# A change to a kernel

A Trainium2 kernel in raw Bass. Each change is traced through the code before it is run; then its result is given, and at the end why.

## The inputs

From the reference program:

~~~python
D_MODEL = 1024
BATCH = 1
SEQ = 256
DEPTH = 1
HEAD_DIM = 64
N_BRANCHES = 4
BRANCH_WIDTH = D_MODEL // 4
A_HEADS = BRANCH_WIDTH // HEAD_DIM
A_PATTERNS = ((128, 1), (512, 4), (2048, 16))
A_BLOCK = 128
B_HEADS = BRANCH_WIDTH // HEAD_DIM
B_LATENT = D_MODEL // 16
IDX_HEADS = 8
IDX_DIM = 32
TOPK_MAX = 256
TOPK_DIV = 4
Q_BLOCK = 128
C_HEADS = 4
C_KEY_DIM = 32
C_VAL_DIM = BRANCH_WIDTH // C_HEADS
C_GATE_RANK = 16
C_GATE_TAU = 16.0
C_CHUNK = 64
D_HEADS = 4
D_HEAD_SIZE = BRANCH_WIDTH // D_HEADS
D_DECAY_RANK = 16
D_ICLR_RANK = 16
D_GATE_RANK = 32
D_GN_EPS = 64e-5
D_IN_WIDTH = 3 * BRANCH_WIDTH + D_DECAY_RANK + D_ICLR_RANK + D_GATE_RANK
RPB_BUCKETS = 32
RPB_MAX_DIST = 2048
RPB_HEADS = A_HEADS + B_HEADS
MOE_GROUPS = 4
MOE_PER_GROUP = 8
MOE_EXPERTS = MOE_GROUPS * MOE_PER_GROUP
MOE_TOPK = 2
MOE_HIDDEN = 256
DN_ALPHA = (2 * DEPTH) ** 0.25
DN_BETA = (8 * DEPTH) ** -0.25
LN_EPS = 1e-5
IN_WIDTH = sum(w for _, w in IN_SPLITS)
DEPTH_2 = 2
GRID_W = 64
def setup_inputs(seed=0):
    out = dict(first_inputs(seed))
    for name, value in second_inputs(seed + 1).items():
        if name != "x":
            out[name + "_2"] = value
    return out
def setup_inputs(seed=0):
    import zlib
    import numpy as np
    out = dict(_drawn_inputs(seed))
    spreads = {}
    factors = {'b_kv_gain': 5.534,
     'c_a_up': 2.863,
     'c_norm_gain': 4.887,
     'd_w2': 4.626,
     'd_a0': 6.289,
     'd_k_k': 8.0,
     'd_k_a': 4.491,
     'd_gn_w': 6.473,
     'd_gn_b': 8.0,
     'ln_b': 3.063,
     'router_g_bias': 8.0,
     'router_e_bias': 7.97,
     'ctx_2': 5.646,
     'l0_q_gain_2': 8.0,
     'l0_k_gain_2': 8.0,
     'l0_rpb_2': 8.0,
     'l0_ln1_b_2': 2.796,
     'l0_conv_b_2': 8.0,
     'l0_ln2_b_2': 2.796,
     'l1_cq_gain_2': 8.0,
     'l1_ckv_gain_2': 8.0,
     'l1_w_uq_2': 5.625,
     'l1_ln1_b_2': 2.926,
     'l1_conv_b_2': 36.273,
     'l1_ln2_b_2': 2.868}
    for name, (base, spread) in spreads.items():
        noise = np.random.default_rng([zlib.crc32(name.encode()), seed]).standard_normal(out[name].shape)
        drawn = base * np.exp(spread * noise) if base else spread * noise
        out[name] = __import__('jax').numpy.asarray(drawn.astype(out[name].dtype))
    for name, factor in factors.items():
        out[name] = (out[name] * factor).astype(out[name].dtype)
    return out
~~~

## The kernel

This version passes the check below. Parts that the changes do not touch are left out, as marked.

~~~python
import math
from contextlib import ExitStack
import numpy as np
import concourse.bass as bass
from concourse import mybir
F32 = mybir.dt.float32
F32R = mybir.dt.float32r
ALU = mybir.AluOpType
ACT = mybir.ActivationFunctionType
AX = mybir.AxisListType
P = 128
D = 1024
KC = D // P
S = 256
NBANK = 8
RING = 6
# ... lines 17 to 23 stand in the diff
TAKEN = -3e38
ALPHA1 = 2.0 ** 0.25
ALPHA2 = 4.0 ** 0.25
EXPERTS = 32
# ... lines 28 to 30 left out
CH = 64
NCH = S // CH
# ... lines 33 to 45 left out
def stream_plan():
    order = [("in", 26), ("ada0", ADA // 128), ("ada1", ADA // 128), ("merge", 40), ("out", 8)]
    order += [("moe", 6 * EXPERTS)]
    order += [("l0in", 18), ("l0out", 8), ("l0upA", 24), ("l0downA", HF), ("l0upB", 20), ("l0downB", HF)]
    order += [("l1in", 9), ("l1uq", 12), ("l1ukv", 4), ("l1out", 8), ("l1upA", 24), ("l1downA", HF), ("l1upB", 20),
              ("l1downB", HF)]
    first, at = {}, 0
    for name, n in order:
# ... lines 54 to 60 stand in the diff
    for e in range(EXPERTS):
        tiles += [("gate", e), ("up", e)]
        if e:
            tiles.append(("down", e - 1))
    return tiles + [("down", EXPERTS - 1)]
# ... lines 66 to 86 left out
def build(nc, wall, consts, params, xin, ctxin, rpb_pad, out, upto=99):
    first, n_tiles, stage_tiles = stream_plan()
    split_order = [first[st] + n for st in SPLIT for n in range(stage_tiles[st])]
# ... lines 90 to 95 stand in the diff
        return t
    with ExitStack() as ctx:
# ... lines 98 to 102 left out
        def sem(name):
            if name not in sems:
                sems[name] = ctx.enter_context(nc.semaphore(name))
            return sems[name]
        ring = sb("ring", [P, RING, TILE])
        w_hi = sb("w_hi", [P, SPLIT_RING, TILE], F32R)
        w_lo = sb("w_lo", [P, SPLIT_RING, TILE], F32R)
        con = sb("con", [P, NCONST])
        par = sb("par", [P, NPARAM])
        XC = sb("XC", [P, KC, 2 * S])
        BIG = sb("BIG", [P, 3 * 4096])
        BIGR = as_f32r("BIG_f32r", 3 * 4096)
        MOD = sb("MOD", [P, 2, 48, 2])
        SC1 = sb("SC1", [P, 2, 2, 8, 2])
# ... lines 117 to 122 left out
        def c_(name):
            o, n = CONST[name]
            return con[:, o:o + n]
# ... lines 126 to 145 left out
        HB = BIG[:, 8192:12288]
# ... lines 147 to 202 left out
        def ln_bufs(n):
            z = Z[:, 0:KC * n].rearrange("p (k t) -> p k t", k=KC)
            sq = SQ[:, 0:KC * n].rearrange("p (k t) -> p k t", k=KC)
            return z, sq
# ... lines 207 to 216 left out
        def in_split(n):
            return [BIGR[:, o:o + KC * n].rearrange("p (k t) -> p k t", k=KC) for o in (8192, 4096)]
# ... lines 219 to 221 left out
        Q0 = a2.take(5, 512)
        qb = a2.take(4, 512)
        kb = a2.take(4, 512)
# ... lines 225 to 238 stand in the diff
        u_raw = aF.take(2, 512)
        gp = aF.take(2, 2, S + 2)
# ... lines 241 to 256 left out
        bank_ready = [sem(f"bank_ready{b}") for b in range(NBANK)]
        bank_free = [sem(f"bank_free{b}") for b in range(NBANK)]
        w_ready = [sem(f"weights_in_slot{s}") for s in range(RING)]
        w_free = sem("ring_slots_freed")
        w_high = sem("weight_high_parts")
        w_split = sem("weight_tiles_split")
        w_used = sem("split_tiles_used")
# ... lines 264 to 308 left out
        def nth(which):
            return KC * "abcdef".index(which)
# ... lines 311 to 313 left out
        def add(*names):
            plan.extend(names)
# ... lines 316 to 334 left out
            add(("gt", m, 0), ("gt", m, 1), ("br", m, 0), ("br", m, 1))
        add(*[("out1", m) for m in range(KC)], ("mean", "a"), ("var", "a"))
# ... lines 337 to 344 stand in the diff
            for j in chunks:
                add(("l0g", j), ("l0v", j))
            add(*[("l0down", half, m) for m in range(KC)])
        add(("mean", "d"), ("var", "d"))
        add(*[("l1in", m) for m in range(9)], "cqms", "ckvms1")
# ... lines 350 to 359 left out
        job, at, uses = {}, 0, [0] * NBANK
# ... lines 361 to 371 left out
        def bank(eng, name):
            b, use = job[name]
            eng.wait_ge(bank_ready[b], use)
            return ps[b]
        def evacuated(eng, name):
            b, use = job[name]
            eng.wait_ge(bank_free[b], use)
        def frees(ins, name):
            ins.then_inc(bank_free[job[name][0]], 1)
# ... lines 381 to 384 left out
        def _(sp):
            for t in range(RING):
                if t == 1:
                    sp.wait_ge(sem("x_in"), 16)
                sp.dma_start(ring[:, t, :], wall[t]).then_inc(w_ready[t], 16)
            t = RING
            while t < n_tiles:
# ... lines 392 to 396 left out
                if rounds > 1:
                    with sp.Fori(0, rounds) as r:
                        for q in range(RING):
                            sp.wait_ge(freed, r * RING + (place[old] + q + 1))
                            sp.dma_start(ring[:, (t + q) % RING, :], wall[r * RING + (t + q)])\
                                .then_inc(w_ready[(t + q) % RING], 16)
                    t += rounds * RING
                while t < end:
                    sp.wait_ge(freed, place[t - RING] + 1)
                    sp.dma_start(ring[:, t % RING, :], wall[t]).then_inc(w_ready[t % RING], 16)
# ... lines 407 to 412 left out
        def _(gp_):
# ... lines 414 to 435 left out
            gp_.dma_start(scr_gate, gateT[0:EXPERTS, :]).then_inc(sem("gate_rows"), 16)
            gp_.wait_ge(sem("gate_rows"), 16)
            gp_.dma_start(gate_bc, bass.AP(scr_gate.tensor, 0, [[0, P], [S, EXPERTS], [1, S]])).then_inc(sem("gate_bc"), 16)
            gp_.wait_ge(sem("na_rows"), 16)
            gp_.wait_ge(sem("moe_hidden"), EXPERTS)
# ... lines 441 to 448 left out
        def _(pe):
            state = {"tile": None, "held": 1, "pending": None, "at": 0}
            def open_(name):
                b, use = job[name]
                while plan[state["at"]] in ("MOE", "UKV"):
                    state["at"] += 1
                assert plan[state["at"]] == name, (plan[state["at"]], name)
                state["at"] += 1
                if use > 1:
                    pe.wait_ge(bank_free[b], use - 1)
                return ps[b]
            def mm(o, lhsT, rhs, start=True, stop=True, done=None, **kw):
                ins = nc.tensor.matmul(o, lhsT, rhs, start=start, stop=stop, **kw)
                note(ins, done)
            def note(ins, done):
                if done is not None:
                    ins.then_inc(bank_ready[job[done][0]], 1)
                elif state["pending"] is not None:
                    ins.then_inc(*state["pending"])
                    state["pending"] = None
            def tile(stage, n):
                t = first[stage] + n
                if t != state["tile"]:
                    if state["tile"] is not None:
                        assert t == state["tile"] + 1, (stage, n, state)
                        free = w_used if state["tile"] in split_at else w_free
                        more = 0
                        if state["pending"] is not None:
                            assert state["pending"][0] is free
                            more = state["pending"][1]
                        state["pending"] = (free, state["held"] + more)
                        state["held"] = 1
                    if t in split_at:
                        pe.wait_ge(w_split, split_at[t] + 1)
                    else:
                        pe.wait_ge(w_ready[t % RING], 16 * (t // RING + 1))
                    state["tile"] = t
                if t in split_at:
                    return w_hi[:, split_at[t] % SPLIT_RING, :], w_lo[:, split_at[t] % SPLIT_RING, :]
                return ring[:, t % RING, :]
            def hold(stage, n0, n):
                ws = [tile(stage, n0)]
                for q in range(1, n):
                    t = first[stage] + n0 + q
                    pe.wait_ge(w_ready[t % RING], 16 * (t // RING + 1))
# ... lines 494 to 508 stand in the diff
                    split_product(o, w, (n0 + k) % BLOCKS, x[0][:, k, :], x[1][:, k, :], k == 0, k == nk - 1,
                                  bank_ready[job[name][0]] if k == nk - 1 else None)
            def wblk(stage, n):
                return tile(stage, n // BLOCKS)[:, (n % BLOCKS) * P:(n % BLOCKS + 1) * P]
            def linear(name, stage, n0, nk, x, o=None, done=True):
                b = open_(name) if o is None else o
                for k in range(nk):
                    mm(b, wblk(stage, n0 + k), x(k), k == 0, k == nk - 1, name if done and k == nk - 1 else None)
# ... lines 517 to 519 left out
            def attention(st, specs, before, ukv=None):
                for item in att_order(st, len(specs)):
# ... lines 522 to 528 left out
                    _, what, i = item
# ... lines 530 to 541 left out
                    else:
# ... lines 543 to 545 left out
                        for t in range(nk // P):
                            mm(b[r0:r0 + 64, 0:P], s["v"][t], PT[:, i % NP, t, :], t == 0, t == nk // P - 1,
                               item if t == nk // P - 1 else None)
            def norm_sums(which, n):
                z, sq = ln_bufs(n)
                for what, src in (("mean", z), ("var", sq)):
                    b = open_((what, which))
                    for k in range(KC):
                        pe.wait_ge(sem(f"{what}_in"), nth(which) + k + 1)
                        mm(b[:, 0:n], c_("ones"), src[:, k, :], k == 0, k == KC - 1,
                           (what, which) if k == KC - 1 else None)
            pe.wait_ge(sem("x_in"), 16)
            for n, name in enumerate(IN_BLOCKS):
# ... lines 559 to 577 left out
            for t in range(2):
                mm(b[:, t * 256:(t + 1) * 256], F["ckv"][0:64, 0, t * P:(t + 1) * P], p_("w_uv")[0:64, :],
                   done="vb" if t else None)
            for i in range(2):
                for q in range(4):
                    b = open_(("ix", i, q))
                    r = slice(32 * q, 32 * q + 32)
                    for m in range(2):
                        mm(b[:, m * S:(m + 1) * S], F["iq"][r, m, i * P:(i + 1) * P], F["ik"][r, 0, :],
                           done=("ix", i, q) if m else None)
            pe.wait_ge(sem("small_act"), 4)
            for name, r0, k in (("dw", R_W, 16), ("da", R_A, 16), ("dg", R_G, 32)):
                b = open_(name)
                for m in range(2):
                    mm(b[:, m * S:(m + 1) * S], p_("lora")[r0:r0 + k, m * P:(m + 1) * P], small_act[r0:r0 + k, :],
                       done=name if m else None)
# ... lines 594 to 615 left out
            for h in range(4):
                b = open_(("catt", h))
                r = slice(32 * h, 32 * h + 32)
                for c in range(NCH):
                    o = b[64 * (c % 2):64 * (c % 2) + 64, (c // 2) * CH:(c // 2 + 1) * CH]
                    mm(o, C["ki"][r, c * CH:(c + 1) * CH], C["qd"][r, c * CH:(c + 1) * CH],
                       done=("catt", h) if c == NCH - 1 else None, tile_position=(32 * h, 64 * (c % 2)))
# ... lines 623 to 690 left out
            for c in range(NCH):
                def per_pair(what, terms):
                    for p in range(2):
                        b = open_((what, c, p))
                        r = slice(64 * p, 64 * p + 64)
                        for m in range(2):
                            ts = terms(r, m)
# ... lines 698 to 700 left out
                cs = slice(c * CH, (c + 1) * CH)
# ... lines 702 to 744 left out
            pe.wait_ge(sem("ln_out"), KC)
# ... lines 746 to 752 left out
            for t in range(2):
                pe.wait_ge(sem("gate_ready"), t + 1)
                transpose(b[0:EXPERTS, t * P:(t + 1) * P], rt[:, t, 11, :], ident, "gateT" if t else None)
# ... lines 756 to 759 left out
            for bb in range(4):
# ... lines 761 to 769 stand in the diff
                    for m in range(2):
                        n = base + 2 * part + m
                        w = split_tile(n, r)
                        if n == 0:
                            state["pending"] = (w_free, 1)
                        for k in range(KC):
                            split_product(b[:, m * S:(m + 1) * S], w, k, mx_hi[:, k, :], mx_lo[:, k, :],
                                          k == 0, k == KC - 1,
                                          sem("moe_gate" if part == 0 else "moe_up") if m == 1 and k == KC - 1 else None)
            def down(e_par, base, r=None, last=False):
                for k in range(2):
                    w = split_tile(base + k, r)
                    for m in range(KC):
                        split_product(ps[4 + m // 2][:, (m % 2) * S:(m % 2 + 1) * S], w, m, mh_hi[:, e_par, k, :],
# ... lines 784 to 791 left out
            end = 4 + 6 * (EXPERTS - 2)
            hidden(1, end)
            pe.wait_ge(sem("moe_hidden"), EXPERTS - 1)
            down(0, end + 4)
            pe.wait_ge(sem("moe_hidden"), EXPERTS)
            down(1, end + 6, last=True)
            state["tile"] = first["moe"] + stage_tiles["moe"] - 1
            pe.wait_ge(sem("z_written"), KC)
# ... lines 800 to 823 stand in the diff
            evacuated(pe, ("l0in", 5))
            attention("att2", att2, lambda i: None)
            evacuated(pe, ("att2", "O", 63))
            for m in range(KC):
                b = open_(("l0out", m))
# ... lines 829 to 835 stand in the diff
                    chunks = range(UP_A) if half == 0 else range(UP_A, FF)
                    for j in chunks:
                        for q, nm in enumerate((f"l{l}g", f"l{l}v")):
                            b = open_((nm, j))
                            split_linear((nm, j), f"l{l}up{part}", (j - chunks[0]) * 16 + q * KC, KC, x, b[:, 0:n])
                    pe.wait_ge(sem("ff_split"), l * FF + (half + 1) * HF)
                    for m in range(KC):
                        b = open_((f"l{l}down", half, m))
                        split_linear((f"l{l}down", half, m), f"l{l}down{part}", m * HF, HF, u, b[:, 0:n])
            ffn(0, 512)
# ... lines 846 to 856 stand in the diff
                mm(b[:, 0:S], c_("ones"), sq1[:, k, 0:S], k == 0, k == 5, "cqms" if k == 5 else None)
            b = open_("ckvms1")
            for k in range(2):
                mm(b, c_("ones"), sq1[:, 6 + k, :], k == 0, k == 1, "ckvms1" if k == 1 else None)
            b = open_("krope")
            evacuated(pe, ("l1in", 2))
# ... lines 863 to 870 left out
            for m in range(8):
                b = open_(("qrope", m))
                evacuated(pe, ("uq", m))
                mm(b[0:96, :], c_("rot")[0:96, 0:96], q1[0:96, 2 * m:2 * m + 2, :].rearrange("p a b -> p (a b)"),
                   done=("qrope", m))
# ... lines 876 to 900 left out
        def _(act):
# ... lines 902 to 913 left out
            def tell(ins, name):
                counts[name] = counts.get(name, 0) + 1
                ins.then_inc(sem(name), 1)
            f = nc.scalar.activation
            fed = [0]
            def feed(stage, n):
                t = first[stage] + n
                upto_ = split_at[min(t + SPLIT_RING, run_end(t + 1)) - 1] + 1
                for i in range(fed[0], upto_):
                    t = split_order[i]
                    act.wait_ge(w_ready[t % RING], 16 * (t // RING + 1))
                    if i >= SPLIT_RING:
                        act.wait_ge(w_used, i - SPLIT_RING + 1)
                    f(w_hi[:, i % SPLIT_RING, :], ring[:, t % RING, :], ACT.Copy).then_inc(w_high, 1)
                fed[0] = max(fed[0], upto_)
            def attention(st, specs, Pb, PT, L):
                n = len(specs)
                for i in range(n + NP):
                    if i < n:
# ... lines 933 to 935 left out
                        if i >= NP:
                            b, use = job[(st, "T", i - NP)]
                            act.wait_ge(bank_ready[b], use)
# ... lines 939 to 947 left out
                    if 0 <= j < n:
                        nk = specs[j]["nk"]
                        if j >= NP:
                            b, use = job[(st, "O", j - NP)]
                            act.wait_ge(bank_ready[b], use)
# ... lines 953 to 955 left out
            def layer_norm(which, n, gname, bname, dst, eps=None):
                z, sq = ln_bufs(n)
                for k in range(KC):
                    act.wait_ge(sem("centred"), nth(which) + k + 1)
                    tell(f(sq[:, k, :], z[:, k, :], ACT.Square), "var_in")
                act.wait_ge(sem("var_eps"), nth(which) // KC + 1)
                tell(f(lnst[:, 2, 0:n], lnst[:, 1, 0:n], ACT.Sqrt), "ln_std")
                for k in range(KC):
# ... lines 964 to 969 stand in the diff
            act.dma_start(con[:, :], consts).then_inc(sem("consts_in"), 16)
            act.dma_start(XC[:, :, S:2 * S], ctxin.rearrange("k p t -> p k t")).then_inc(sem("ctx_in"), 16)
# ... lines 972 to 980 left out
            for n, name in enumerate(IN_BLOCKS):
# ... lines 982 to 990 left out
                scale = HEAD_SCALE if name[:2] in ("aq", "bq") else 1.0
# ... lines 992 to 1095 left out
            for k in range(KC):
                act.wait_ge(sem("ln_out"), k + 1)
# ... lines 1098 to 1104 left out
            frees(f(gateT[0:EXPERTS, :], bank(act, "gateT")[0:EXPERTS, 0:S], ACT.Copy), "gateT")
            evacuated(act, "gateT")
            tell(f(SV[0:1, 40:41], gateT[0:1, 0:1], ACT.Copy), "gateT_ready")
            if upto <= 4:
                return
            def highs(c, n, r=None):
# ... lines 1111 to 1119 stand in the diff
                    .then_inc(sem("moe_silu"), 1)
            def hidden_high(par_, n):
# ... lines 1122 to 1124 left out
                f(mh_hi[:, par_, :, :], m_t[:, par_, :, :], ACT.Copy).then_inc(sem("moe_high"), 1)
# ... lines 1126 to 1135 left out
            with act.Fori(0, (EXPERTS - 4) // 2) as r:
                for s in range(2):
                    expert((1 + s) % 2, r * 2 + (3 + s), 16 + 6 * s, r)
            e = EXPERTS - 1
# ... lines 1140 to 1150 stand in the diff
                elif n >= 14:
                    o = V0[:, :, P + (n - 14) * P:P + (n - 13) * P]
                elif n < 5:
                    o = Q0[:, n, :]
                elif n < 10:
                    o = qb[:, n - 6, :]
                else:
# ... lines 1158 to 1169 stand in the diff
                    if stage is not None:
                        feed(stage, (m * HF + HF - 1) // BLOCKS)
# ... lines 1172 to 1174 left out
                    if m >= 2 or stage is not None and stage[-1] == "B":
                        act.wait_ge(sem("z_written"), z_n - 1)
                    g = 16 if stage is None else 40
                    ts = lnst[:, m % 2, 0:n]
                    ins = f(ts[:, 0:S], b[:, 0:S], ACT.Copy, scale=MOD[:, l, g + m, 0:1])
                    if n > S:
                        ins = f(ts[:, S:n], b[:, S:n], ACT.Copy, scale=MOD[:, l, g + m, 1:2])
                    frees(ins, name(m))
            gated_n = [KC]
            gated(lambda m: ("l0out", m), 0, 512)
            feed("l0upA", 0)
# ... lines 1186 to 1195 stand in the diff
                done = 0
                for half, part in enumerate("AB"):
                    chunks = range(UP_A) if half == 0 else range(UP_A, FF)
                    for j in chunks:
                        feed(f"l{l}up{part}", 2 * (j - chunks[0]))
# ... lines 1201 to 1214 left out
                    while done < (half + 1) * HF:
                        hidden_high(done)
# ... lines 1217 to 1226 stand in the diff
                elif n == 2:
                    o, src = kr1[64:96, :], b[64:96, :]
                else:
                    o, src = cq1[:, n - 3, :], b[:, 0:S]
                frees(f(o, src, ACT.Copy), ("l1in", n))
# ... lines 1232 to 1251 left out
        def _(dve):
# ... lines 1253 to 1256 left out
            fed = [0]
            def low(i, t, r_need):
                dve.wait_ge(w_high, r_need)
                V.tensor_tensor(w_lo[:, i % SPLIT_RING, :], ring[:, t % RING, :],
                                w_hi[:, i % SPLIT_RING, :].bitcast(F32), ALU.subtract).then_inc(w_split, 1)
            def feed(stage, n):
                t = first[stage] + n
                upto_ = split_at[min(t + SPLIT_RING, run_end(t + 1)) - 1] + 1
                for i in range(fed[0], upto_):
                    low(i, split_order[i], i + 1)
                fed[0] = max(fed[0], upto_)
# ... lines 1268 to 1278 left out
            def tell(ins, name):
                counts[name] = counts.get(name, 0) + 1
                ins.then_inc(sem(name), 1)
            def attention(st, specs, Pb, L):
                n = len(specs)
                for i in range(n + NP + 1):
                    if st == "att3" and i % 2 == 0 and i < n:
                        h = i // 2
                        b = bank(dve, ("kT", h))
                        if h >= 2:
                            dve.wait_ge(bank_ready[job[(st, "S", i - 3)][0]], job[(st, "S", i - 3)][1])
# ... lines 1290 to 1329 left out
            def layer_norm(which, n, eps):
# ... lines 1331 to 1341 left out
                dve.wait_ge(sem("ln_std"), nth(which) // KC + 1)
                step(V.reciprocal(lnst[:, 2, 0:n], lnst[:, 2, 0:n]))
                dve.wait_ge(sem("centred"), nth(which) + KC)
# ... lines 1345 to 1400 left out
            for c in range(NCH):
                cs = slice(c * CH, (c + 1) * CH)
# ... lines 1403 to 1445 left out
            for m in range(2):
                for c in range(NCH):
                    cs = slice(c * CH, (c + 1) * CH)
# ... lines 1449 to 1561 left out
            z, _ = ln_bufs(S)
# ... lines 1563 to 1618 left out
            if upto <= 4:
                return
# ... lines 1621 to 1627 stand in the diff
                    .then_inc(sem("moe_gated"), 1)
            def raw_hidden(par_, n):
# ... lines 1630 to 1654 left out
            with dve.Fori(0, (EXPERTS - 4) // 2) as r:
                for s in range(2):
                    expert((1 + s) % 2, r * 2 + (3 + s), 16 + 6 * s, r)
            e = EXPERTS - 1
# ... lines 1659 to 1681 stand in the diff
                    if k < KC:
# ... lines 1683 to 1693 stand in the diff
            dve.wait_ge(sem("ctx_in"), 16)
            dve.wait_ge(sem("mods"), 4)
# ... lines 1696 to 1718 stand in the diff
                for m in range(KC):
                    if stage is not None:
                        feed(stage, (m * HF + HF - 1) // BLOCKS)
# ... lines 1722 to 1725 left out
                    else:
                        step(V.scalar_tensor_tensor(zz[:, m, :], XC[:, m, 0:n], ALPHA2, part, ALU.mult, ALU.add),
                             "z_written")
                    if stage is None or stage[-1] == "B":
                        step(V.tensor_copy(SV[0:1, 54:55], zz[0:1, m, 0:1]), "mean_in")
# ... lines 1731 to 1737 stand in the diff
                cb = p_(f"l{l}convb")
                step(V.memset(gp[:, :, :, :], 0.0), "pad_zero")
                raw, split = 0, 0
                for half, part in enumerate("AB"):
# ... lines 1742 to 1774 left out
            def hidden_low(l, j, n):
# ... lines 1776 to 1785 stand in the diff
            frees(V.tensor_scalar(lnst[:, 1, :], b[:, :], 1.0 / 256, 1e-6, ALU.mult, ALU.add), "ckvms1")
# ... lines 1787 to 1807 left out
            for m in range(8):
# ... lines 1809 to 1811 left out
                frees(V.tensor_tensor(t, b, bc(c_("sinm")[0:96, :], 2), ALU.mult), ("qrope", m))
                evacuated(dve, ("qrope", m))
                step(V.tensor_tensor(qq, qq, bc(c_("cosm")[0:96, :], 2), ALU.mult))
                step(V.tensor_tensor(qq, qq, t, ALU.add), "q1_roped")
            attention("att3", att3, att2_P, None)
# ... lines 1817 to 1823 stand in the diff
                dve.wait_ge(sem("ln_out"), nth("f") + k + 1)
                step(V.tensor_copy(SV[0:1, 58:59], X1[0:1, k, 0:1]), "result_chunks")
def shape_constants():
# ... lines 1827 to 1834 left out
    rot = np.zeros((P, P))
# ... lines 1836 to 1883 left out
def lay_out(v):
    f32 = np.float32
    def blocks(w, order="mk"):
        kk, mm = w.shape
# ... lines 1888 to 1918 left out
    moe = {"gate": v["moe_w_gate"][0], "up": v["moe_w_up"][0], "down": v["moe_w_down"][0]}
# ... lines 1920 to 1940 left out
    for which in (1, 0):
# ... lines 1942 to 2008 left out
~~~

## The check

Each version is built for the chip and then run in the instruction-level simulator with its race detector on. The run must end, and the outputs must be finite and agree with the reference within bounds. A version can fail by a data race, a semaphore race, a deadlock, NaN or inf, wrong values, a read of memory that it has not written, or a refusal by the build. The simulator fills memory that was never written with NaN and refuses most reads of bytes that still belong to an earlier tile.

## Change 1, to the kernel above

~~~diff
--- before.py
+++ after.py
@@ -17,7 +17,7 @@
 SPLIT_RING = 3
 BLOCKS = 8
 TILE = BLOCKS * P
-NP = 4
+NP = 3
 NEG = -1e30
 HEAD_SCALE = 64 ** -0.5
 MLA_SCALE = 96 ** -0.5
@@ -54,7 +54,7 @@
         first[name] = at
         at += n
     return first, at, dict(order)
-SPLIT = ("moe", "l0upA", "l0downA", "l0upB", "l0downB", "l1upA", "l1downA", "l1upB", "l1downB")
+SPLIT = ("moe", "l0in", "l0upA", "l0downA", "l0upB", "l0downB", "l1in", "l1upA", "l1downA", "l1upB", "l1downB")
 UP_A = HF + 1
 def moe_tiles():
     tiles = []
@@ -90,6 +90,7 @@
     split_at = {t: i for i, t in enumerate(split_order)}
     whole_at = {t: i for i, t in enumerate(t for t in range(n_tiles) if t not in split_at)}
     moe0 = first["moe"]
+    split0 = split_at[moe0]
     def run_end(t):
         while t < n_tiles and (t in split_at) == ((t - 1) in split_at or t == 0):
             t += 1
@@ -225,14 +226,13 @@
         V0 = a2.take(4, 640)
         yT0 = a2.take(8, 512)
         na_bias = a2.take(8, 2, S)
-        H = HB.rearrange("p (k t) -> p k t", k=KC)
         aP = Arena(SQ, 4096)
         att2_P = aP.take(NP, 512)
         att2_PT = aP.take(NP, 4, P)
         aL = Arena(Z, 4096)
         att2_L = aL.take(3, 512)
         tq = aL.take(5, 512)
-        tq2 = aP.region[:, 0:2560].rearrange("p (a b) -> p a b", a=5)
+        tq2 = yT0[:, 0:5, :]
         aF = Arena(AR, arena_n, 0, ARR)
         u_hi = aF.take_f32r(HF, 512)
         u_lo = aF.take_f32r(HF, 512)
@@ -337,8 +337,10 @@
         add(("rt", 0), ("rt", 1), "gateT")
         plan.append("MOE")
         add(("mean", "b"), ("var", "b"))
-        add(*[("l0in", m) for m in range(18)])
-        add(*[("qms", m) for m in range(5)], *[("rope0", m) for m in range(5)])
+        L0_ORDER = [("l0in", m) for m in range(7)] + [("qms", m) for m in range(5)] \
+            + [("l0in", m) for m in range(7, 13)] + [("rope0", m) for m in range(5)] \
+            + [("l0in", m) for m in range(13, 18)]
+        add(*L0_ORDER)
         add(*att_order("att2", 64))
         add(*[("l0out", m) for m in range(KC)], ("mean", "c"), ("var", "c"))
         for half, chunks in enumerate((range(UP_A), range(UP_A, FF))):
@@ -494,15 +496,16 @@
                     ws.append(ring[:, t % RING, :])
                 state["tile"], state["held"] = first[stage] + n0 + n - 1, n
                 return ws
-            def split_product(o, w, blk, x_hi, x_lo, start, stop, done=None, **kw):
-                cs = slice(blk * P, (blk + 1) * P)
-                terms = ((w[0], x_lo), (w[1], x_hi), (w[0], x_hi))
-                for n, (a, b_) in enumerate(terms):
-                    ins = nc.tensor.matmul(o, a[:, cs], b_, start=start and n == 0, stop=stop and n == 2, **kw)
+            def split_sum(o, a, b_, start, stop, done=None, **kw):
+                for n, (l, r) in enumerate(((a[0], b_[1]), (a[1], b_[0]), (a[0], b_[0]))):
+                    ins = nc.tensor.matmul(o, l, r, start=start and n == 0, stop=stop and n == 2, **kw)
                     if n == 2 and done is not None:
                         ins.then_inc(done, 1)
                     elif n == 0:
                         note(ins, None)
+            def split_product(o, w, blk, x_hi, x_lo, start, stop, done=None, **kw):
+                cs = slice(blk * P, (blk + 1) * P)
+                split_sum(o, (w[0][:, cs], w[1][:, cs]), (x_hi, x_lo), start, stop, done, **kw)
             def split_linear(name, stage, n0, nk, x, o):
                 for k in range(nk):
                     w = tile(stage, (n0 + k) // BLOCKS)
@@ -761,9 +764,10 @@
                 mm(ps[4 + bb][:, :], c_("zeros"), con[:, 0:512], True, False, skip_group_check=True)
             pe.wait_ge(sem("x_split"), KC)
             def split_tile(n, r=None, last=False):
-                pe.wait_ge(w_split, n + 1 if r is None else r * 12 + (n + 1))
+                i = split0 + n
+                pe.wait_ge(w_split, i + 1 if r is None else r * 12 + (i + 1))
                 state["pending"] = (w_used, 1)
-                return w_hi[:, n % SPLIT_RING, :], w_lo[:, n % SPLIT_RING, :]
+                return w_hi[:, i % SPLIT_RING, :], w_lo[:, i % SPLIT_RING, :]
             def hidden(e_par, base, r=None):
                 for part in range(2):
                     b = ps[2 * e_par + part]
@@ -800,24 +804,29 @@
             norm_sums("b", S)
             if upto <= 5:
                 return
-            pe.wait_ge(sem("h_ready"), 2 * KC)
-            for n in range(18):
-                b = open_(("l0in", n))
-                if n == 5 or n >= 14:
+            pe.wait_ge(sem("h_split"), KC)
+            x = in_split(512)
+            for kind, n in L0_ORDER:
+                if kind == "qms":
+                    b = open_(("qms", n))
+                    pe.wait_ge(sem("q0_sq"), n + 1)
+                    mm(b, c_("blockones"), tq2[:, n, :], done=("qms", n))
+                elif kind == "rope0":
+                    b = open_(("rope0", n))
+                    pe.wait_ge(sem("q0_normed"), n + 1)
+                    mm(b[:, 0:S], c_("rot"), Q0[:, n, 0:S], done=("rope0", n))
+                elif n == 5 or n >= 14:
+                    b = open_(("l0in", n))
+                    w = tile("l0in", n)
                     for t in range(4):
+                        ts = slice(t * P, (t + 1) * P)
                         for k in range(KC):
-                            mm(b[:, t * P:(t + 1) * P], H[:, k, t * P:(t + 1) * P], wblk("l0in", n * KC + k),
-                               k == 0, k == KC - 1, ("l0in", n) if t == 3 and k == KC - 1 else None)
+                            cs = slice(k * P, (k + 1) * P)
+                            last = t == 3 and k == KC - 1
+                            split_sum(b[:, ts], (x[0][:, k, ts], x[1][:, k, ts]), (w[0][:, cs], w[1][:, cs]),
+                                      k == 0, k == KC - 1, bank_ready[job[("l0in", n)][0]] if last else None)
                 else:
-                    linear(("l0in", n), "l0in", n * KC, KC, lambda k: H[:, k, :], b)
-            for m in range(5):
-                b = open_(("qms", m))
-                pe.wait_ge(sem("q0_sq"), m + 1)
-                mm(b, c_("blockones"), tq2[:, m, :], done=("qms", m))
-            for m in range(5):
-                b = open_(("rope0", m))
-                pe.wait_ge(sem("q0_normed"), m + 1)
-                mm(b[:, 0:S], c_("rot"), Q0[:, m, 0:S], done=("rope0", m))
+                    split_linear(("l0in", n), "l0in", n * KC, KC, x, open_(("l0in", n)))
             pe.wait_ge(sem("q0_roped"), 5)
             for n in range(17, 5, -1):
                 evacuated(pe, ("l0in", n))
@@ -829,7 +838,7 @@
                 linear(("l0out", m), "l0out", m * KC, KC, lambda k: yT0[:, k, :], b)
             norm_sums("c", 512)
             def ffn(l, n):
-                pe.wait_ge(sem("h_split"), KC * (l + 1))
+                pe.wait_ge(sem("h_split"), KC * (2 * l + 2))
                 x = in_split(n)
                 u = [u_hi[:, :, 0:n], u_lo[:, :, 0:n]]
                 for half, part in enumerate("AB"):
@@ -846,11 +855,12 @@
             norm_sums("d", 512)
             if upto <= 6:
                 return
-            pe.wait_ge(sem("h_ready"), 4 * KC)
+            pe.wait_ge(sem("h_split"), 3 * KC)
+            x = in_split(512)
             for n in range(9):
                 b = open_(("l1in", n))
                 w = 512 if n < 3 else S
-                linear(("l1in", n), "l1in", n * KC, KC, lambda k: H[:, k, 0:w], b[:, 0:w])
+                split_linear(("l1in", n), "l1in", n * KC, KC, [q[:, :, 0:w] for q in x], b[:, 0:w])
             b = open_("cqms")
             pe.wait_ge(sem("cq_sq"), 1)
             for k in range(6):
@@ -964,6 +974,11 @@
                     act.wait_ge(sem("scaled"), nth(which) + k + 1)
                     tell(f(dst(k), z[:, k, :], ACT.Identity, bias=p_(bname)[:, k:k + 1], scale=p_(gname)[:, k:k + 1]),
                          "ln_out")
+            def h_high(n, which):
+                z, _ = ln_bufs(n)
+                for k in range(KC):
+                    act.wait_ge(sem("h_raw"), KC * which + k + 1)
+                    tell(f(in_split(n)[0][:, k, :], z[:, k, :], ACT.Copy), "h_high")
             act.dma_start(X1, xin.rearrange("k p t -> p k t")).then_inc(sem("x_in"), 16)
             act.wait_ge(w_ready[3], 16)
             act.dma_start(par[:, :], params).then_inc(sem("params_in"), 16)
@@ -1111,9 +1126,10 @@
                 for i in range(c, c + n):
                     need = 16 * ((moe0 + i) // RING + 1)
                     act.wait_ge(w_ready[(moe0 + i) % RING], need if r is None else r * (16 * 12 // RING) + need)
-                    if i >= SPLIT_RING:
-                        act.wait_ge(w_used, i - SPLIT_RING + 1 if r is None else r * 12 + (i - SPLIT_RING + 1))
-                    f(w_hi[:, i % SPLIT_RING, :], ring[:, (moe0 + i) % RING, :], ACT.Copy).then_inc(w_high, 1)
+                    q = split0 + i
+                    if q >= SPLIT_RING:
+                        act.wait_ge(w_used, q - SPLIT_RING + 1 if r is None else r * 12 + (q - SPLIT_RING + 1))
+                    f(w_hi[:, q % SPLIT_RING, :], ring[:, (moe0 + i) % RING, :], ACT.Copy).then_inc(w_high, 1)
             def silu(par_, n):
                 act.wait_ge(sem("moe_gate"), n + 1)
                 f(m_sg[:, par_, :, :], ps[2 * par_].rearrange("p (a b) -> p a b", a=2), ACT.Silu)\
@@ -1140,11 +1156,18 @@
             expert(1, e, 6 * e - 2, last=True)
             hidden_high(1, e)
             highs(6 * EXPERTS - 2, 2)
-            fed[0] = 6 * EXPERTS
+            fed[0] = split0 + 6 * EXPERTS
+            feed("l0in", 0)
             layer_norm("b", S, "ln2g", "ln2b", lambda k: X1[:, k, :])
             if upto <= 5:
                 return
+            h_high(512, 0)
             for n in range(18):
+                if n == 9:
+                    for m in range(5):
+                        act.wait_ge(sem("q0_ms"), m + 1)
+                        tell(f(tq[:, m, :], tq[:, m, :], ACT.Sqrt, scale=HEAD_SCALE ** -2 if m < 4 else 1.0), "q0_rms")
+                feed("l0in", n)
                 b = bank(act, ("l0in", n))
                 if n == 5:
                     o = V0[:, :, 0:P]
@@ -1158,12 +1181,9 @@
                     o = kb[:, n - 10, :]
                 src = b.rearrange("p (a b) -> p a b", a=4) if n == 5 or n >= 14 else b[:, :]
                 frees(f(o, src, ACT.Copy, scale=HEAD_SCALE if 6 <= n < 10 else 1.0), ("l0in", n))
-            for m in range(5):
-                evacuated(act, ("l0in", m))
-                tell(f(tq2[:, m, :], Q0[:, m, :], ACT.Square), "q0_sq")
-            for m in range(5):
-                act.wait_ge(sem("q0_ms"), m + 1)
-                tell(f(tq[:, m, :], tq[:, m, :], ACT.Sqrt, scale=HEAD_SCALE ** -2 if m < 4 else 1.0), "q0_rms")
+                if n < 5:
+                    evacuated(act, ("l0in", n))
+                    tell(f(tq2[:, n, :], Q0[:, n, :], ACT.Square), "q0_sq")
             attention("att2", att2, att2_P, att2_PT, att2_L)
             def gated(name, l, n, stage=None):
                 for m in range(KC):
@@ -1186,10 +1206,7 @@
             layer_norm("c", 512, "l0ln1g", "l0ln1b", lambda k: XC[:, k, :])
             def ffn(l, n):
                 ns = n // S
-                z, _ = ln_bufs(n)
-                for k in range(KC):
-                    act.wait_ge(sem("h_raw"), KC * l + k + 1)
-                    tell(f(in_split(n)[0][:, k, :], z[:, k, :], ACT.Copy), "h_high")
+                h_high(n, 2 * l + 1)
                 def hidden_high(j):
                     act.wait_ge(sem("ff_raw"), l * FF + j + 1)
                     tell(f(u_hi[:, j % HF, 0:n], u_raw[:, j % 2, 0:n], ACT.Copy), "ff_high")
@@ -1217,10 +1234,13 @@
                         done += 1
                     gated(lambda m: (f"l{l}down", half, m), l, n, f"l{l}down{part}")
             ffn(0, 512)
+            feed("l1in", 0)
             layer_norm("d", 512, "l0ln2g", "l0ln2b", lambda k: XC[:, k, :])
             if upto <= 6:
                 return
+            h_high(512, 2)
             for n in range(9):
+                feed("l1in", n)
                 b = bank(act, ("l1in", n))
                 if n < 2:
                     o, src = ckv1[:, n, :], b[:, :]
@@ -1621,7 +1641,8 @@
             dve.wait_ge(sem("gate_bc"), 16)
             def lows(c, n, r=None):
                 for i in range(c, c + n):
-                    low(i, moe0 + i, i + 1 if r is None else r * 12 + (i + 1))
+                    q = split0 + i
+                    low(q, moe0 + i, q + 1 if r is None else r * 12 + (q + 1))
             def gated_hidden(par_, n):
                 dve.wait_ge(sem("moe_silu"), n + 1)
                 V.tensor_tensor(m_t[:, par_, :, :], m_sg[:, par_, :, :], gate_of(n), ALU.mult)\
@@ -1659,23 +1680,16 @@
             expert(1, e, 6 * e - 2, last=True)
             hidden_low(1, e)
             lows(6 * EXPERTS - 2, 2)
-            fed[0] = 6 * EXPERTS
+            fed[0] = split0 + 6 * EXPERTS
             dve.wait_ge(sem("moe_down"), EXPERTS)
             for m in range(KC):
                 step(V.scalar_tensor_tensor(z[:, m, :], X1[:, m, :], ALPHA1, ps[4 + m // 2][:, (m % 2) * S:(m % 2 + 1) * S],
                                             ALU.mult, ALU.add), "z_written")
                 step(V.tensor_copy(SV[0:1, 54:55], z[0:1, m, 0:1]), "mean_in")
+            feed("l0in", 0)
             layer_norm("b", S, 1e-5)
             def modulate(l, q, n, which):
-                hh = H if n == 512 else HB[:, 0:KC * S].rearrange("p (k t) -> p k t", k=KC)
-                sh = 24 * q
-                for k in range(KC):
-                    dve.wait_ge(sem("ln_out"), nth(which) + k + 1)
-                    for s in range(n // S):
-                        tell(V.tensor_scalar(hh[:, k, s * S:(s + 1) * S], XC[:, k, s * S:(s + 1) * S],
-                                             SC1[:, l, q, k, s:s + 1], MOD[:, l, sh + k, s:s + 1], ALU.mult, ALU.add),
-                             "h_ready")
-            def modulate_split(l, n, which):
+                before = KC * (2 * l + q)
                 hi, lo = in_split(n)
                 zz, _ = ln_bufs(n)
                 for k in range(KC + 1):
@@ -1683,11 +1697,11 @@
                         dve.wait_ge(sem("ln_out"), nth(which) + k + 1)
                         for s in range(n // S):
                             ss = slice(s * S, (s + 1) * S)
-                            ins = V.tensor_scalar(zz[:, k, ss], XC[:, k, ss], SC1[:, l, 1, k, s:s + 1],
-                                                  MOD[:, l, 24 + k, s:s + 1], ALU.mult, ALU.add)
+                            ins = V.tensor_scalar(zz[:, k, ss], XC[:, k, ss], SC1[:, l, q, k, s:s + 1],
+                                                  MOD[:, l, 24 * q + k, s:s + 1], ALU.mult, ALU.add)
                         tell(ins, "h_raw")
                     if k:
-                        dve.wait_ge(sem("h_high"), KC * l + k)
+                        dve.wait_ge(sem("h_high"), before + k)
                         tell(rest(lo[:, k - 1, :], zz[:, k - 1, :], hi[:, k - 1, :]), "h_split")
             if upto <= 5:
                 return
@@ -1696,23 +1710,29 @@
             modulate(0, 0, 512, "b")
             dve.wait_ge(sem("na_bias"), 16 * 32)
             for h in range(8):
+                feed("l0in", h // 2)
                 step(V.tensor_tensor(na_bias[:, h, :, :], na_bias[:, h, :, :], bc(c_("na_mask"), 2), ALU.add))
+            feed("l0in", 6)
             for m in range(5):
                 b = bank(dve, ("qms", m))
                 frees(V.tensor_scalar(tq[:, m, :], b[:, :], 1.0 / 64, 1e-6, ALU.mult, ALU.add), ("qms", m))
                 evacuated(dve, ("qms", m))
                 step(V.tensor_copy(SV[0:1, 55:56], tq[0:1, m, 0:1]), "q0_ms")
+            feed("l0in", 8)
             for m in range(5):
+                feed("l0in", 8 + m // 2)
                 dve.wait_ge(sem("q0_rms"), m + 1)
                 step(V.reciprocal(tq[:, m, :], tq[:, m, :]))
                 g = p_("q_gain") if m < 4 else p_("k_gain")
                 step(V.scalar_tensor_tensor(Q0[:, m, :], Q0[:, m, :], g, tq[:, m, :], ALU.mult, ALU.mult), "q0_normed")
+            feed("l0in", 13)
             for m in range(5):
                 b = bank(dve, ("rope0", m))
                 frees(V.tensor_tensor(tq[:, m, 0:S], b[:, 0:S], c_("sin64"), ALU.mult), ("rope0", m))
                 evacuated(dve, ("rope0", m))
                 step(V.tensor_tensor(Q0[:, m, 0:S], Q0[:, m, 0:S], c_("cos64"), ALU.mult))
                 step(V.tensor_tensor(Q0[:, m, 0:S], Q0[:, m, 0:S], tq[:, m, 0:S], ALU.add), "q0_roped")
+            feed("l0in", 17)
             attention("att2", att2, att2_P, att2_L)
             def residual(name, n, stage=None):
                 zz, _ = ln_bufs(n)
@@ -1731,7 +1751,7 @@
             residual(lambda m: ("l0out", m), 512)
             feed("l0upA", 0)
             layer_norm("c", 512, 1e-6)
-            modulate_split(0, 512, "c")
+            modulate(0, 1, 512, "c")
             def ffn(l, n):
                 ns = n // S
                 cw = p_(f"l{l}conv").rearrange("p (w j) -> p w j", w=3)
@@ -1776,10 +1796,12 @@
                 dve.wait_ge(sem("ff_high"), l * FF + j + 1)
                 tell(rest(u_lo[:, j % HF, 0:n], u_raw[:, j % 2, 0:n], u_hi[:, j % HF, 0:n]), "ff_split")
             ffn(0, 512)
+            feed("l1in", 0)
             layer_norm("d", 512, 1e-6)
             if upto <= 6:
                 return
             modulate(1, 0, 512, "d")
+            feed("l1in", 8)
             b = bank(dve, "cqms")
             frees(V.tensor_scalar(lnst[:, 0, 0:S], b[:, 0:S], 1.0 / 768, 1e-6, ALU.mult, ALU.add), "cqms")
             b = bank(dve, "ckvms1")
@@ -1817,7 +1839,7 @@
             residual(lambda m: ("l1out", m), S)
             feed("l1upA", 0)
             layer_norm("e", S, 1e-6)
-            modulate_split(1, S, "e")
+            modulate(1, 1, S, "e")
             ffn(1, S)
             layer_norm("f", S, 1e-6)
             for k in range(KC):
~~~

### Trace

**1. Hunks, in order.**
- `NP` 4→3 resizes `att2_P`/`att2_PT`.
- `SPLIT` gains `l0in` and `l1in`, which alters `split_order`, `split_at` and `whole_at`.
- `split0` is new.
- `H` is gone, and `tq2` moves to `yT0[:, 0:5, :]`.
- `L0_ORDER` interleaves l0in, qms and rope0 in the bank plan.
- `split_sum` is factored out of `split_product`.
- The MoE helpers index with `split0 + n`.
- PE l0in and l1in use split products on `in_split(512)` and wait on `h_split`. The ffn wait becomes `KC * (2 * l + 2)`.
- ACT gets `h_high`, `feed("l0in", …)` and `feed("l1in", …)`. The `Square` and `Sqrt` for q0 move into the l0in loop.
- DVE gets one `modulate` for all cases, plus `feed` calls at l0in, through the rotary work, and at l1in.

**2. MoE indices.** "moe" is first in `SPLIT`, so `split_at[moe0]` = 0 and `split0` = 0. Slots `q % 3` and the waits `r * 12 + (q + 1)` keep their values, so this hunk is neutral.

**3. Split indices.** From the plan, `l0upA` has 24 tiles at two per chunk, so UP_A = 12 and HF = 11. The starting indices are moe 0, l0in 192, l0upA 210, l0downA 234, l0upB 245, l0downB 265, l1in 276. In the stream, moe is directly before l0in and `l0downB` is directly before `l1in`. Both boundaries are therefore split tile to split tile, which the old order never had.

**4. `h_split` and `h_high` counts.** `modulate` uses `before = KC * (2 * l + q)`, giving 0, 8, 16, 24. PE waits for 8 (l0in), 16 (ffn 0), 24 (l1in) and 32 (ffn 1). ACT's `h_high(…, which)` is called with 0, 1, 2, 3 and waits `8 * which + k + 1` on `h_raw`; `h_raw` is told once per k. The counts agree.

**5. `tq2` in `yT0`.** ACT writes chunk n with `Square` and tells `q0_sq`. PE waits `n + 1` before reading. Attention output reaches `yT0` only after the rotary work: PE waits `q0_roped` ≥ 5 before `attention("att2")`. `aP` needs 3·512 + 3·512 = 3072 of 4096 columns. Nothing wrong is visible. The extent of arena `a2` against BIG columns 4096:8192 stands in left-out lines.

**6. Could the interleaved l0in order block itself?**
- ACT at n = 9 waits `q0_ms`, which needs the qms jobs. PE does those after l0in 6, and ACT has already squared chunks 0 to 4.
- DVE's `feed("l0in", 6)` needs `w_high` 201. ACT's feed at n = 6 supplies it once `w_used` ≥ 198, which the first matmul of l0in 6 gives.
- DVE's `feed("l0in", 13)` precedes its rotary work and needs index 207, so ACT needs `w_used` ≥ 205. That comes from the first matmul of l0in 13, after the five rope0 matmuls. Those need only `q0_normed`, all told before this feed, and free banks.

No cycle shows in the middle of this stage. The exact bank assignment is in left-out lines.

**7. How a split tile is released on PE.** `tile()` sets `state["pending"] = (free, state["held"] + more)` only when the next tile is opened. `note` attaches it to the next matmul that carries no `done`. So tile i is counted in `w_used` by the first matmul of the tile after it. The first matmul of `l0downB` tile 10 (index 275) brings `w_used` to 275. Index 275 itself is released only by the first l1in matmul. `norm_sums("d")` stands between them, but its matmuls have no pending to carry.

**8. What does ACT ask for at l1in?**
- The last `gated` feed in ffn 0 uses m = 7: (77 + 10) // 8 = 10. With t at index 275, `run_end(t + 1)` now runs on into l1in, so `upto_` = 278. Indices 276 and 277 are fed; 277 needs `w_used` ≥ 275, which PE gives. `fed[0]` = 278.
- Then comes the new `feed("l1in", 0)`. Here t is at index 276 and `min(t + 3, run_end(t + 1)) - 1` is index 278, so `upto_` = 279.
- For i = 278 ACT executes `act.wait_ge(w_used, i - SPLIT_RING + 1)`, a wait for 276. The count stands at 275.

**9. Can PE supply the missing count?** PE must first finish `norm_sums("d", 512)`. Its "var" part waits `var_in` at `nth("d") + k + 1`. `var_in` is told by ACT's `Square` inside `layer_norm("d", …)`, which is queued after the blocked feed. After that, l1in also waits `h_split` ≥ 24, which needs `ln_out` and `h_high` from ACT. DVE cannot help: its own `feed("l1in", 0)` waits `w_high` ≥ 279 from the same ACT. The cycle is ACT → PE → ACT and does not depend on timing.

**10. The same shape after MoE.** With `fed[0] = split0 + 192`, `feed("l0in", 0)` goes up to i = 194 and waits `w_used` ≥ 192. Each `split_tile` sets `(w_used, 1)`, and tile 0 is overridden to `w_free`, so the MoE tiles visibly give 191. The 192nd comes from `tile("l0in", 0)` through `state["tile"] = first["moe"] + …`. That stands after `norm_sums("b", S)`, which needs ACT's `layer_norm("b")`, queued behind the feed. What `down(…, last=True)` adds is in left-out lines, so an extra increment there cannot be excluded. On the printed lines this is the same cycle, met earlier. Before the change it was harmless: `feed("l0upA", 0)` also wanted 192, but unsplit l0in tiles had already triggered that release.

**11. Other feeds before a norm.** `feed("l0upA", 0)` and `feed("l1upA", 0)` follow unsplit tiles (`l0out`, and `l1uq` through `l1out`), whose first matmul has released the last split tile. Only the two new boundaries have the fault.

**12. Weighing.** The prefetch across a layer norm asks for three free slots while the last one is released only after that norm. This happens on every schedule, at l0in on the printed lines and at l1in in any case unless hidden lines add a count. Possible overlaps in the hidden arenas would be less certain. The forecast is a hang: ACT on `w_used`, DVE on `w_high`, PE on `var_in`.

Verdict before the run: it deadlocks (chance of passing: 6 in 100).

### Result

The version deadlocked.

~~~text
DeadlockException: Deadlock detected!
simulate(): machine quiescent with 61 timeline(s) still parked — deadlock:
  core 0 I-10365: parked on SemWait { wait: SyncWait { sync_type: semaphore, id: 125, ant_name: Some("split_tiles_used"), wait_mode: sem_ge_imm, wait_value: Some(192), wait_reg: None }, receive_overhead_ns: 8 }
  core 0 I-13521: parked on SemWait { wait: SyncWait { sync_type: semaphore, id: 123, ant_name: Some("weight_high_parts"), wait_mode: sem_ge_imm, wait_value: Some(195), wait_reg: None }, receive_overhead_ns: 7 }
[cut]
~~~

## Trying a fix

Trace step 10 already found it: I-10365 is the `split_tiles_used` wait for 192 in ACT's `feed("l0in", 0)`, and I-13521 is DVE's `weight_high_parts` wait for 195. Step 8 names the twin at `l1in`. Both pairs of feeds must follow their norm. The message is cut after these two.

~~~diff
--- before.py
+++ after.py
@@ -1158,5 +1158,4 @@
             highs(6 * EXPERTS - 2, 2)
             fed[0] = split0 + 6 * EXPERTS
-            feed("l0in", 0)
             layer_norm("b", S, "ln2g", "ln2b", lambda k: X1[:, k, :])
             if upto <= 5:
@@ -1235,5 +1234,4 @@
                     gated(lambda m: (f"l{l}down", half, m), l, n, f"l{l}down{part}")
             ffn(0, 512)
-            feed("l1in", 0)
             layer_norm("d", 512, "l0ln2g", "l0ln2b", lambda k: XC[:, k, :])
             if upto <= 6:
@@ -1687,5 +1685,4 @@
                                             ALU.mult, ALU.add), "z_written")
                 step(V.tensor_copy(SV[0:1, 54:55], z[0:1, m, 0:1]), "mean_in")
-            feed("l0in", 0)
             layer_norm("b", S, 1e-5)
             def modulate(l, q, n, which):
@@ -1797,5 +1794,4 @@
                 tell(rest(u_lo[:, j % HF, 0:n], u_raw[:, j % 2, 0:n], u_hi[:, j % HF, 0:n]), "ff_split")
             ffn(0, 512)
-            feed("l1in", 0)
             layer_norm("d", 512, 1e-6)
             if upto <= 6:
~~~

The feeds already in the input loops take over. At l0in, indices 192 and 193 need only `w_used` 190 and 191; once 192 is split and `h_split` is 8, the first matmul gives 192. At l1in, 276 and 277 come from the last `gated` and `residual` feeds, and the first matmul gives 276. No count changes. The remaining risk is a hidden fault: bank order around rope0, the ring's left-out waits, or an overlap of arenas with `in_split(512)`. Chance of passing: 79 in 100.

The patched version failed with a data race.

~~~text
RaceCondition: Single-core race (core 0)
WRITE(BIG) without proper synchronization with prior op READ(BIG) which is Activation instruction #491, but this WRITE is only synchronized with Activation instructions through #490.
Prior Instruction I-10378 : ACT Activation wait:S[scaled]>=10 out=[dt.float32@XC_set+512:[[4096, 128], [1, 256]]] in=[dt.float32@BIG_set+256:[[12288, 128], [1, 256]], dt.float32@par_set+50:[[1263, 128], [1, 1]], dt.float32@par_set+34:[[1263, 128], [1, 1]], 0] func=ActivationFunctionType.Identity  update:S[ln_out]++1
[cut]
~~~

### A second try, on top of the first

The first deadlock is gone: the run passed ACT's old feed at `l0in`, and a race behind it shows. I-10378 is chunk 1 of `layer_norm("b", S, …)`: it waits `scaled` ≥ 10, reads BIG from column 256 for 256 columns and raises `ln_out` to 10. The writer's own line is cut; the numbers fit DVE's `modulate(0, 0, 512, "b")`. With k = 0 it waits only for `ln_out` ≥ 9, yet `zz[:, 0, :]` is 512 wide and covers z chunks 0 and 1 of the 256-wide norm. Its s = 1 half writes columns 256 to 511. The change set this off by placing the raw result in `zz`, where the old code wrote `H`. The repair must wait for all eight norm chunks, `nth("b") + KC`. Calls "c", "d" and "e" use equal widths, so their per-chunk waits hold.

~~~diff
--- before.py
+++ after.py
@@ -1705,4 +1705,5 @@
             dve.wait_ge(sem("ctx_in"), 16)
             dve.wait_ge(sem("mods"), 4)
+            dve.wait_ge(sem("ln_out"), nth("b") + KC)
             modulate(0, 0, 512, "b")
             dve.wait_ge(sem("na_bias"), 16 * 32)
~~~

ACT tells `ln_out` eight times in `layer_norm("b")` with no need of `h_raw`, so the wait for 16 ends and orders every z read before the first `zz` write. It adds no increment and no cycle. What remains is later code that has not run yet: bank order at rope0, the `l1in` boundary, and left-out buffers of layer 1 that may share columns with the low parts or `zz`. These weigh moderately. Chance of passing: 77 in 100.

The patched version passed the check.

The run confirms that the feeds and the wait together cure both faults; neither the `l1in` edits nor any hunk was tested alone, and the patched version was not run on a chip. "must follow their norm" is false: an earlier release of the last slot would also do. "must wait for all eight" is false: k = 0 needs `ln_out` 10. The patch over-orders there, and gives up some overlap and feeding 192 and 193 ahead of the norm.

## Why change 1 failed

The first rule comes from the code: in one engine's queue, a wait must not stand ahead of work that its own increment depends on. The MoE lines also stood in the passing kernel. There l0in was unsplit, so its first tile released the last MoE slot before anyone fed `l0upA`. A chip would hang too; the Trainium skill's page on hangs names unsatisfiable semaphore waits.

The second rule: a wait before a write must count every reader's chunk whose columns the write touches; a wait for the chunk of the same number is enough only when the write reaches into no later chunk. A 512-column chunk k of `zz` lies over the 256-column chunks 2k and 2k + 1, so it needs 2k + 2 norm chunks, at most `KC`. Before the change, the result went to `H`, in other columns of BIG, so `ln_out` had to order only the reads of `XC`, cut alike on both sides.

The trace in hindsight. The forecast was right. Step 10 decided it: its count matches the message. It did not name DVE's wait for 195 on `w_high`, but index 194 implies it, and step 12 names DVE on `w_high`. It rested partly on the left-out `down(…, last=True)` lines; the result settles that no extra count comes. Steps 8 and 9 recount correctly (278, 279, 276 against 275), but the l1in hang was not run, since the first try mended both places. The words "never had" in step 3 hold only for boundaries with a norm between them: the split stages `l0upA` and `l0downA` were already adjacent in the old order.

One fault was missed. Step 4 checked only totals, not which columns of `z` each `ln_out` count covers when `modulate(0, 0, 512, "b")` follows a norm of width S. The deadlock came first; the first try's run then showed the race, and the patched version waits for the whole norm.

To carry over. When a stage joins a prefetched ring, find which instruction releases the previous stage's last slot, and check that no feeder waits for it ahead of work that instruction needs. When a writer moves to a buffer viewed with another chunk width, recount its waits in bytes or columns covered.
